# A change to a kernel

A Trainium2 kernel in raw Bass for eight cores. Each change is traced through the code before it is run; then its result is given, and at the end why.

## The inputs

From the reference program:

~~~python
D_MODEL = 1024
BATCH = 4
SEQ = 4096
DEPTH = 1
N_META = 16
MIX_WIDTH = D_MODEL
ATTN_WIDTH = MIX_WIDTH // 2
POOL_WIDTH = MIX_WIDTH - ATTN_WIDTH
ATTN_HEADS = 4
ATTN_VDIM = ATTN_WIDTH // ATTN_HEADS
ATTN_QKDIM = ATTN_VDIM // 2
POOL_WINDOWS = (2, 4, 8, 16)
POOL_GROUPS = len(POOL_WINDOWS)
POOL_GDIM = POOL_WIDTH // POOL_GROUPS
N_EXPERTS = 16
EC_CAPACITY_FACTOR = 2
D_FF_EXPERT = 2816
Q_BLOCK = 128
EPS = 1e-6
IN_WIDTH = 4 * ATTN_HEADS * ATTN_QKDIM + ATTN_WIDTH + POOL_WIDTH
def setup_inputs(seed: int = 0) -> dict:
    key = jax.random.key(seed)
    ks = jax.random.split(key, 16)
    f32 = jnp.float32
    nrm = lambda k, s, sc: jax.random.normal(k, s, f32) * sc
    return {
        "x": jax.random.normal(ks[0], (BATCH, SEQ, D_MODEL), f32),
        "meta_tokens": nrm(ks[1], (N_META, D_MODEL), 1.0),
        "g_mix": 1.0 + nrm(ks[2], (DEPTH, D_MODEL), 0.02),
        "w_in": nrm(ks[3], (DEPTH, D_MODEL, IN_WIDTH), D_MODEL ** -0.5),
        "lam_vecs": nrm(ks[4], (DEPTH, 4, ATTN_QKDIM), 0.1),
        "subln_gain": 1.0 + nrm(ks[5], (DEPTH, ATTN_VDIM), 0.02),
        "pool_w": nrm(ks[6], (DEPTH, POOL_GROUPS, POOL_GDIM, POOL_GDIM), POOL_GDIM ** -0.5),
        "pool_scale": 1.0 + nrm(ks[7], (DEPTH, POOL_WIDTH), 0.02),
        "w_o": nrm(ks[8], (DEPTH, MIX_WIDTH, D_MODEL), MIX_WIDTH ** -0.5),
        "g_ffn": 1.0 + nrm(ks[9], (DEPTH, D_MODEL), 0.02),
        "router_w": nrm(ks[10], (DEPTH, D_MODEL, N_EXPERTS), D_MODEL ** -0.5),
        "w_gate": nrm(ks[11], (DEPTH, N_EXPERTS, D_MODEL, D_FF_EXPERT), D_MODEL ** -0.5),
        "w_up": nrm(ks[12], (DEPTH, N_EXPERTS, D_MODEL, D_FF_EXPERT), D_MODEL ** -0.5),
        "w_down": nrm(ks[13], (DEPTH, N_EXPERTS, D_FF_EXPERT, D_MODEL), D_FF_EXPERT ** -0.5),
        "g_final": 1.0 + nrm(ks[14], (D_MODEL,), 0.02),
    }
~~~

## The kernel

This version passes the check below. Parts that the changes do not touch are left out, as marked.

~~~python
from contextlib import ExitStack
import math
import numpy as np
import ml_dtypes
import concourse.bass as bass
import concourse.mybir as mybir
from concourse.bass_utils import run_bass_kernel_spmd
F32 = mybir.dt.float32
BF16 = mybir.dt.bfloat16
I32 = mybir.dt.int32
ALU = mybir.AluOpType
AF = mybir.ActivationFunctionType
AX = mybir.AxisListType
D = 1024
L = 4112
NT = 33
LP = NT * 128
NE = 16
CAP = 514
FF = 2816
NF = FF // 128
NP = NF // 2
EPS = 1e-6
LAM_INIT = 0.2
SLOT_TILES = [(2, 128), (130, 128), (258, 128), (386, 128), (0, 2)]
NBLK = 33
RING, NSTG = 14, 6
TOTAL = NE * NBLK
STEPS = 88
HALF_BITS = 13
SEG = 4 * 128 + 16
WINDOWS = (2, 4, 8, 16)
CH = 384
NCH = LP // CH
QB = 3
NTO = 16
NXT = 4
HORD = (3, 0, 2, 1)
NPT, NTMP, AV_GAP = 7, 4, 2
CAST_LAG = 9
NACC = 3
class Eng:
    def __init__(self, nc, e):
        self.nc = nc
        self.e = e
        self.passed = {}
    def wait_ge(self, sem, v):
        if v > self.passed.get(sem.num, 0):
            self.passed[sem.num] = v
            self.e.wait_ge(sem, v)
class Sems:
    def __init__(self, nc):
        self.nc = nc
        self.by = {}
    def __getitem__(self, name):
        if name not in self.by:
            self.by[name] = self.nc.alloc_semaphore(name="s_" + name)
        return self.by[name]
def slope(h):
    return 2.0 ** (-2.0 * (h + 1))
# ... lines 61 to 75 left out
    before, inside, after = [], [], []
# ... lines 77 to 93 left out
def exp_order(items):
    todo, out = list(items), []
    while todo:
        k = 1 if len(todo) > 1 and todo[0][0] == "d" and todo[1][0] != "d" else 0
        out.append(todo.pop(k))
        if k:
            out.append(todo.pop(0))
    return out
TILE_STEPS = [("aT", 1, 300, 0), ("aE", 1, 0, 0.4), ("w0", 1, 1024, 0), ("w1", 1, 1024, 0), ("w2", 1, 1024, 0), ("w3", 1, 1024, 0),
# ... lines 103 to 106 left out
DRAIN_STEPS = ["aT", "aE", "w0", "w1", "w2", "w3", "h0", "w4", "w5", "t0", "w6", "t1", "w7", "e0", "h1", "l0", "sq", "l1", "t2", "t3", "e1", "n2"]
DRAIN_NEXT = [("aT", "l2"), ("aE", "l3"), ("w1", "mx"), ("w2", "ex"), ("w4", "sm")]
DRAIN = 100
UNIT_COST = (1.2, 1.2, 1.1, 1.05)
def drain_tiles(slots, a):
    order = []
    for i in range(QB):
        g = NT - QB + i
        for what in DRAIN_STEPS:
            order.append((g, what))
            if i:
                order += [(g - 1, y) for x, y in DRAIN_NEXT if x == what]
    order += [(NT - 1, y) for x, y in DRAIN_NEXT]
    for k, x in enumerate(order):
        slots[a + 13 + k]["tile"].append(x)
# ... lines 122 to 219 left out
    ex, i = divmod(b, NBLK)
# ... lines 221 to 249 left out
def build():
    nc = bass.Bass("TRN2", target_bir_lowering=False)
    S = Sems(nc)
    def din(name, shape, dt=F32):
        return nc.dram_tensor(name, list(shape), dt, kind="ExternalInput").ap()
# ... lines 255 to 278 left out
    validm_d = din("validm", [128, NT])
    vm1_d = din("validm1", [128, NT])
    corr_d = din("pool_corr", [128, 4, 16])
    same_d = din("same_expert", [128, 128])
    sel_d = din("sel", [128, NE])
    orow_d = din("out_rows", [128, NTO], I32)
    out = nc.dram_tensor("out", [128 * NTO, D], F32, kind="ExternalOutput").ap()
    hsum = nc.dram_tensor("hsum", [LP, D], F32, kind="Internal").ap()
    n2d = nc.dram_tensor("n2d", [LP, D], BF16, kind="Internal").ap()
    pTd = nc.dram_tensor("pTd", [512, LP], BF16, kind="Internal").ap()
    pTd_v = pTd.rearrange("(g p) t -> p g t", p=128)
    w_o_v = w_o.rearrange("(c p) n -> p c n", p=128)
    p_order, p_at = proj_units()
# ... lines 292 to 298 left out
    d_of = {i: p for p, i in d_at.items()}
# ... lines 300 to 302 left out
    with ExitStack() as g_:
        def sb(name, shape, dt=F32, es=g_):
            return es.enter_context(nc.sbuf_tensor("sb_" + name, list(shape), dt))
        def ps(name, shape, dt=F32, es=g_):
            return es.enter_context(nc.psum_tensor("ps_" + name, list(shape), dt))
# ... lines 308 to 321 left out
        epsc = sb("epsc", [128, 1])
# ... lines 323 to 327 left out
        P = ps("P", [128, 8, 512])
# ... lines 329 to 337 left out
        with s1:
            KT = sb("KT", [128, 4, LP], BF16, s1)
            QT = sb("QT", [128, 4, LP], BF16, s1)
            Vx = sb("Vx", [128, NT * 520], BF16, s1)
            V = Vx[:].rearrange("p (j h d) -> p j h d", j=NT, h=4)
# ... lines 343 to 345 left out
            with ExitStack() as sa:
# ... lines 347 to 351 left out
                UB = [sb(f"UB{i}", [128, 400], F32, sa) for i in range(6)]
# ... lines 353 to 362 left out
            with ExitStack() as sq_:
                PT = [sb(f"PT{i}", [128, 2, CH], BF16, sq_) for i in range(NPT)]
                tmp = [sb(f"tmp{i}", [128, 2, CH], F32, sq_) for i in range(NTMP)]
                acc = [sb(f"acc{i}", [128, 2, 387], F32, sq_) for i in range(NACC)]
                QZ = [sb(f"QZ{i}", [128, 4, 2, CH], BF16, sq_) for i in range(2)]
# ... lines 368 to 385 left out
        SC = [P[:, 0:2, :], P[:, 2:4, :]]
        OA = P[:, 4:6, :]
        M0, M1 = P[:, 6, :], P[:, 7, :]
        def logits(g):
            return (P[:, 0, :] if g >= NT - QB else M1)[:, 0:NE]
# ... lines 391 to 395 left out
        NCONST = 16 * len(const_loads)
# ... lines 397 to 408 left out
        B = [P[:, i, :] for i in range(8)]
# ... lines 410 to 415 left out
        OH = [sb(f"OH{i}", [128, 3, 128], BF16) for i in range(4)]
        idxv = sb("idxv", [128, 5, 5])
        idxf = sb("idxf", [128, 5])
        idxi = [sb(f"idxi{i}", [128, 5], I32) for i in range(3)]
        gat = [sb(f"gat{i}", [128, 5]) for i in range(3)]
        xg = sb("xg", [128, 5, D], BF16)
        xgT = [sb(f"xgT{i}", [128, 8, 516], BF16) for i in range(2)]
        hidT = sb("hidT", [128, NF, 516], BF16)
        stg = [sb(f"stg{i}", [128, 2048]) for i in range(NSTG)]
        Wr = [sb(f"Wr{i}", [128, 2048], BF16) for i in range(RING)]
        sg = [sb(f"sg{i}", [128, 257]) for i in range(2)]
        yt = [sb(f"yt{i}", [128, D]) for i in range(5)]
        yl = sb("yl", [128, 144])
        NFB = 2 * NSTG
        fb = [stg[i // 2][:, (i % 2) * D:(i % 2 + 1) * D] for i in range(NFB)]
        gfin = sb("gfin", [128, D])
        orow = sb("orow", [128, NTO], I32)
        sqf = Wr[0][:, 0:D]
        ssq3 = sb("ssq3", [128, NTO])
        rstd3 = sb("rstd3", [128, NTO])
        EV = {"act": "evA", "dve": "evD"}
        NEVA = max(n for (k, by, n) in p_at.values() if by == "act")
        NEVD = max(n for (k, by, n) in p_at.values() if by == "dve")
        PRJ = NCH * 15
        def xbank(ex, k):
            return B[(6 * ex + k) % 8]
        def cast_done(E, b):
            sem, n = cast_at[b]
            E.wait_ge(S[sem], n)
        def block_free(E, b):
            ex, i = divmod(b, NBLK)
            if i < 22:
                sem = "ud" if (i % 4 >= 2 if i < 20 else i == 21) else "gd"
                E.wait_ge(S[sem], 44 * ex + (8 * (i // 4) + 8 if i < 20 else 44))
            elif i < 32:
                E.wait_ge(S["wd"], 10 * ex + i - 21)
            else:
                E.wait_ge(S["dn"], 8 * (ex + 1))
        def cast_block(E, e, b, copy):
            E.wait_ge(S["d_w%d" % (b % NSTG)], 16 * (b // NSTG + 1))
            if b >= RING:
                block_free(E, b - RING)
            copy(Wr[b % RING][:], stg[b % NSTG][:]).then_inc(S[cast_at[b][0]], 1)
        def tokens_end(E):
            E.wait_ge(S["aff"], NT)
            E.wait_ge(S["lge"], NT)
            E.wait_ge(S["lgd"], NT)
            E.wait_ge(S["d_h1s"], 16 * NT)
            E.wait_ge(S["d_n2"], 16 * NT)
        def first_pass_end(E):
            E.wait_ge(S["prj"], PRJ)
            E.wait_ge(S["poolmm"], 4 * NCH)
            E.wait_ge(S["evA"], NEVA)
            E.wait_ge(S["evD"], NEVD)
            E.wait_ge(S["pooled"], 4 * NCH)
        def score_free(E, t):
            if t >= 2:
                p = order_s[t - 2]
                if p in d_at:
                    E.wait_ge(S["bi"], d_at[p] + 1)
                else:
                    E.wait_ge(S["ex"], e_at[p] + 1)
        def sync_program(e):
            E = Eng(nc, e)
            def load_x(g):
                if g >= NXT:
                    E.wait_ge(S["nt"], g - NXT + 1)
                e.dma_start(out=xt[g % NXT][:], in_=hx[g * 128:(g + 1) * 128, :]).then_inc(S["d_xt%d" % (g % NXT)], 16)
            def pool_rows_out(c):
                t0 = max(0, c * CH - 8)
                o0 = t0 - (c * CH - 8)
                n = CH + 8 if c == NCH - 1 else CH
                E.wait_ge(S["evA"], p_at[(c, "P", 3)][2])
                E.wait_ge(S["pz"], 9)
                e.dma_start(out=pTd_v[:, :, t0:t0 + n - o0], in_=pTc[c % 2][:, :, o0:n]).then_inc(S["d_ps%d" % (c % 2)], 16)
# ... lines 491 to 495 left out
            def load_w(i):
                if i >= 4:
                    E.wait_ge(S["wcA" if i % 2 else "wcD"], (i - 4) // 2 + 1)
                e.dma_start(out=stgA[i % 4], in_=w_in[i]).then_inc(S["d_ws%d" % (i % 4)], 16)
# ... lines 500 to 524 left out
            for sl in slots_:
                for g, what in sl["tile"]:
# ... lines 527 to 537 left out
                    elif what == "h1":
                        E.wait_ge(S["h1a"], 2 * g + 2)
                        e.dma_start(out=hsum[g * 128:(g + 1) * 128, :], in_=h1t).then_inc(S["d_h1s"], 16)
                    elif what == "n2":
                        E.wait_ge(S["n2b"], g + 1)
                        e.dma_start(out=n2d[g * 128:(g + 1) * 128, :], in_=n2b[:]).then_inc(S["d_n2"], 16)
            tokens_end(E)
            e.dma_start(out=gfin[:], in_=gfin_rep_d).then_inc(S["d_gf"], 16)
            e.dma_start(out=orow[:], in_=orow_d).then_inc(S["d_gf"], 16)
            for b in range(TOTAL):
                if b >= NSTG:
                    cast_done(E, b - NSTG)
                e.dma_start(out=stg[b % NSTG][:], in_=w_blk[b]).then_inc(S["d_w%d" % (b % NSTG)], 16)
            for j in range(NTO):
                E.wait_ge(S["of"], j + 1)
                e.dma_start(out=out[j * 128:(j + 1) * 128, :], in_=fb[j % NFB]).then_inc(S["d_of%d" % (j % NFB)], 16)
            for i in range(NFB):
                E.wait_ge(S["d_of%d" % i], 16 * ((NTO - 1 - i) // NFB + 1))
        def pool_program(e):
            E = Eng(nc, e)
            roots = [0]
            def root(to, frm, eps, done):
                n = frm.shape[1]
                e.tensor_scalar(out=to, in0=frm, scalar1=eps, scalar2=None, op0=ALU.add).then_inc(S["rt0"], 1)
                roots[0] += 1
                E.wait_ge(S["rt0"], roots[0])
                e.tensor_tensor(out=to, in0=to, in1=mhalf[:, 0:n], op=ALU.pow).then_inc(done, 1)
            def rows_scale(g):
                E.wait_ge(S["sqA"], g + 1)
                root(rstdA[:, g:g + 1], ssqA[:, g:g + 1], D * EPS, S["rsA"])
            e.memset(epsc[:], EPS).then_inc(S["pz"], 1)
            e.memset(mhalf[:], -0.5).then_inc(S["pz"], 1)
            for i in range(6):
# ... lines 571 to 584 left out
            def queries(c):
                if c >= 2:
                    E.wait_ge(S["sc"], chunk_end[c - 2])
                for m in range(2):
                    rows = slice(64 * m, 64 * m + 64)
                    e.tensor_copy(out=QZ[c % 2][rows, :, m, :], in_=QT[rows, :, c * CH:(c + 1) * CH]).then_inc(S["qz"], 1)
                    E.wait_ge(S["qz"], 2 * c + m + 1)
# ... lines 592 to 607 left out
            tokens_end(E)
            e.memset(xg[:], 0.0).then_inc(S["mz"], 1)
            e.memset(hidT[:], 0.0).then_inc(S["mz"], 1)
            e.memset(yl[:], 0.0).then_inc(S["mz"], 1)
            E.wait_ge(S["mz"], 3)
            def gather(ex):
                E.wait_ge(S["idx"], ex + 1)
                for st, (s0, ns) in enumerate(SLOT_TILES):
                    if ex:
                        E.wait_ge(S["tr3"], (ex - 1) * 5 + st + 1)
                    e.indirect_dma_start(
                        out=xg[0:ns, st, :], out_offset=None, in_=n2d,
                        in_offset=bass.IndirectOffsetOnAxis(ap=idxi[ex % 3][0:ns, st:st + 1], axis=0),
                    ).then_inc(S["d_g%d" % st], 16)
            def scatter(ex, st, ns):
                e.indirect_dma_start(
                    out=hsum,
                    out_offset=bass.IndirectOffsetOnAxis(ap=idxi[ex % 3][0:ns, st:st + 1], axis=0),
                    in_=yt[st][0:ns, :], in_offset=None, compute_op=ALU.add,
                ).then_inc(S["d_s%d" % st], 16)
            gather(0)
            for ex in range(NE):
                if ex + 1 < NE:
                    gather(ex + 1)
                for st in range(5):
                    E.wait_ge(S["d_s%d" % st], 16 * ex)
                for st, (s0, ns) in enumerate(SLOT_TILES[:4]):
                    E.wait_ge(S["yvA" if st % 2 else "yvD"], 4 * ex + 2 + st // 2 + 1)
                    scatter(ex, st, ns)
                E.wait_ge(S["yvL"], 2 * ex + 2)
                scatter(ex, 4, 2)
            for st in range(5):
                E.wait_ge(S["d_s%d" % st], 16 * NE)
            cast_done(E, TOTAL - 1)
            cast_done(E, TOTAL - 2)
            E.wait_ge(S["d_gf"], 32)
            for j in range(NTO):
                if j >= NFB:
                    E.wait_ge(S["d_of%d" % (j % NFB)], 16 * (j // NFB))
                e.indirect_dma_start(
                    out=fb[j % NFB], out_offset=None, in_=hsum,
                    in_offset=bass.IndirectOffsetOnAxis(ap=orow[:, j:j + 1], axis=0),
                ).then_inc(S["d_hf%d" % (j % NFB)], 16)
        def tensor_program(e):
            E = Eng(nc, e)
            E.wait_ge(S["d_early"], 32)
            def norm_transposes(g):
                bt = (M0, M1)[g % 2].bitcast(BF16).rearrange("p (c n) -> p c n", c=8)
                E.wait_ge(S["nt"], g + 1)
                if g >= 2:
                    E.wait_ge(S["nT"], g - 1)
                for cc in range(8):
                    i = e.transpose(out=bt[:, cc, :], in_=nt[g % 2][:, cc * 128:(cc + 1) * 128], identity=identb[:])
                i.then_inc(S["tr"], 1)
            def unit_bank(u):
                k = p_at[u][0]
                if k >= 6:
                    _, by, n = p_at[p_order[k - 6]]
                    E.wait_ge(S[EV[by]], n)
                return P[:, k % 6, :]
            def pool_products(c):
                for gi in range(4):
                    to = unit_bank((c, "P", gi))
                    E.wait_ge(S["pooled"], 4 * c + gi + 1)
                    e.matmul(to[:, 0:CH], lhsT=pw_b[:, gi, :], rhs=pooled[gi][:], start=True, stop=True).then_inc(S["poolmm"], 1)
# ... lines 673 to 798 left out
            def slots(ex, k, to):
                K = 11 * ex + k
                E.wait_ge(S["bld"], K + 1)
                for jj in range(3):
                    j = 3 * k + jj
                    i = e.matmul(to[:, 0:25], lhsT=OH[K % 4][:, jj, :], rhs=R5[ex % 2][:, j, :, :].rearrange("p a v -> p (a v)"),
                                 start=j == 0, stop=j == NT - 1)
                i.then_inc(S["cmm"], 1)
            def rows_transposed(ex, st, to):
                bt = to[:].bitcast(BF16).rearrange("p (c n) -> p c n", c=8)
                E.wait_ge(S["d_g%d" % st], 16 * (ex + 1))
                if st:
                    E.wait_ge(S["xgT"], 5 * ex + st)
                for cc in range(8):
                    i = e.transpose(out=bt[:, cc, :], in_=xg[:, st, cc * 128:(cc + 1) * 128], identity=identb[:, :])
                i.then_inc(S["tr3"], 1)
# ... lines 815 to 880 left out
            def last_slots(ex):
                E.wait_ge(S["lc"], ex + 1)
                for half in range(2):
                    E.wait_ge(S["yvA"], 4 * ex + 1 + 2 * half)
                    for c4 in range(4):
                        col = (4 * half + c4) * 2
                        i = e.transpose(out=xbank(ex + 1, 4 if half else 7)[:, c4 * 128:(c4 + 1) * 128], in_=yl[:, col:col + 128], identity=identf[:])
                    i.then_inc(S["lt"], 1)
# ... lines 889 to 918 left out
        def vector_program(e):
            E = Eng(nc, e)
            def norm(g):
                E.wait_ge(S["sqA"], g + 1)
                E.wait_ge(S["d_xt%d" % (g % NXT)], 16 * (g // NXT + 1))
                E.wait_ge(S["rsA"], g + 1)
                if g >= 2:
                    E.wait_ge(S["tr"], g - 1)
                e.scalar_tensor_tensor(out=nt[g % 2][:], in0=xt[g % NXT][:], scalar=rstdA[:, g:g + 1], in1=gmix[:], op0=ALU.mult, op1=ALU.mult).then_inc(S["nt"], 1)
# ... lines 928 to 968 left out
            def weight(i):
                E.wait_ge(S["d_ws%d" % (i % 4)], 16 * (i // 4 + 1))
                src = stgA[i % 4].rearrange("p (c n) -> p c n", c=8)
                if i in (0, 4):
                    src = stgA[i % 4].rearrange("p (c h d) -> p c h d", c=8, h=4)
                e.tensor_copy(out=wcasts[i], in_=src).then_inc(S["wcD"], 1)
# ... lines 975 to 982 left out
            def lambdas():
                E.wait_ge(S["d_const"], NCONST)
                lam4 = lam_rep.rearrange("p (i w k) -> p i w k", i=2, w=2)
                e.tensor_tensor(out=lamt[:], in0=lam4[:, :, 0, :], in1=lam4[:, :, 1, :], op=ALU.mult).then_inc(S["lam"], 1)
                E.wait_ge(S["lam"], 1)
                e.tensor_reduce(out=lam2[:], in_=lamt[:], axis=AX.X, op=ALU.add).then_inc(S["lam"], 1)
                e.tensor_copy(out=pw_b[:], in_=pw_f).then_inc(S["pwb"], 1)
            def gains():
                E.wait_ge(S["lamx"], 1)
                e.tensor_tensor(out=neglam[:], in0=lam2[:, 1:2], in1=lam2[:, 0:1], op=ALU.subtract).then_inc(S["lam"], 1)
                E.wait_ge(S["lam"], 3)
                e.tensor_scalar(out=neglam[:], in0=neglam[:], scalar1=-LAM_INIT, scalar2=None, op0=ALU.add).then_inc(S["lam"], 1)
                e.tensor_scalar(out=subln[:], in0=subln[:], scalar1=(1.0 - LAM_INIT) * math.sqrt(128.0), scalar2=None, op0=ALU.mult).then_inc(S["lam"], 1)
                for cc in range(8):
                    e.tensor_scalar(out=rw_g[:, cc, :], in0=rw_f[:, cc, :], scalar1=gffn_col[:, cc:cc + 1], scalar2=32.0, op0=ALU.mult, op1=ALU.mult).then_inc(S["rwg"], 1)
# ... lines 998 to 1032 left out
            def phase_end(k):
                ph = phases[k]
                u = sum(1 for x in unit_phase if x < k)
                A = acc[u % NACC]
# ... lines 1037 to 1207 left out
            def ranks(a, b, n):
                E.wait_ge(S["rt"], n)
                e.scalar_tensor_tensor(out=pos[:, a:b, :], in0=msk[:, a:b, :], scalar=-1001.0, in1=pos[:, a:b, :], op0=ALU.mult, op1=ALU.add).then_inc(S["rt"], 1)
                E.wait_ge(S["rt"], n + 1)
                e.tensor_tensor(out=pos[:, a:b, :], in0=pos[:, a:b, :], in1=basep[:, a:b].unsqueeze(2).to_broadcast([128, b - a, NT]), op=ALU.add).then_inc(S["rt"], 1)
# ... lines 1213 to 1227 left out
            def slot_places(ex):
                n = 2 + 13 * ex + 5
                pe = pos[:, ex, :]
                E.wait_ge(S["vp"], n)
                e.tensor_scalar(out=pb5[:], in0=pe, scalar1=128.0, scalar2=None, op0=ALU.is_ge).then_inc(S["vp"], 1)
                for i in range(2, 6):
                    E.wait_ge(S["vp"], n + i - 1)
                    e.scalar_tensor_tensor(out=pb5[:], in0=pe, scalar=128.0 * i, in1=pb5[:], op0=ALU.is_ge, op1=ALU.add).then_inc(S["vp"], 1)
                E.wait_ge(S["vp"], n + 5)
                if ex:
                    E.wait_ge(S["bld"], 11 * ex)
                e.scalar_tensor_tensor(out=pa[:], in0=pb5[:], scalar=-128.0, in1=pe, op0=ALU.mult, op1=ALU.add).then_inc(S["vp"], 1)
            def slot_values(ex):
                n = 2 + 13 * ex + 11
                E.wait_ge(S["vp"], n)
                e.tensor_tensor(out=eqb[:], in0=iota_s[:, 0:5].unsqueeze(1).to_broadcast([128, NT, 5]),
                                in1=pb5[:].unsqueeze(2).to_broadcast([128, NT, 5]), op=ALU.is_equal).then_inc(S["vp"], 1)
                E.wait_ge(S["vp"], n + 1)
                if ex >= 2:
                    E.wait_ge(S["cmm"], 11 * (ex - 1))
                e.tensor_tensor(out=R5[ex % 2][:], in0=eqb[:].unsqueeze(3).to_broadcast([128, NT, 5, 5]),
                                in1=vals[:].unsqueeze(2).to_broadcast([128, NT, 5, 5]), op=ALU.mult).then_inc(S["vp"], 1)
            def slot_rows(ex, k):
                K = 11 * ex + k
                E.wait_ge(S["vp"], 2 + 13 * ex + 13)
                if K >= 4:
                    E.wait_ge(S["cmm"], K - 3)
                e.tensor_tensor(out=OH[K % 4][:], in0=iota_s[:].unsqueeze(1).to_broadcast([128, 3, 128]),
                                in1=pa[:, 3 * k:3 * k + 3].unsqueeze(2).to_broadcast([128, 3, 128]), op=ALU.is_equal).then_inc(S["bld"], 1)
            def rows_and_gates(ex, frm):
                par = ex % 3
                E.wait_ge(S["cmm"], 11 * (ex + 1))
                if ex:
                    E.wait_ge(S["gt"], 3 * ex)
                e.tensor_copy(out=idxv[:], in_=frm[:, 0:25].rearrange("p (a v) -> p a v", a=5)).then_inc(S["idxv"], 1)
                E.wait_ge(S["idxv"], ex + 1)
                e.scalar_tensor_tensor(out=idxf[:], in0=idxv[:, :, 0], scalar=64.0, in1=idxv[:, :, 1], op0=ALU.mult, op1=ALU.add).then_inc(S["gt"], 1)
                E.wait_ge(S["gt"], 3 * ex + 1)
                if ex >= 3:
                    for st in range(5):
                        E.wait_ge(S["d_s%d" % st], 16 * (ex - 2))
                e.tensor_scalar(out=idxi[par][:], in0=idxf[:], scalar1=0.25, scalar2=None, op0=ALU.add).then_inc(S["idx"], 1)
                e.tensor_tensor(out=gat[par][:], in0=idxv[:, :, 2], in1=idxv[:, :, 3], op=ALU.add).then_inc(S["gt"], 1)
                E.wait_ge(S["gt"], 3 * ex + 2)
                e.tensor_tensor(out=gat[par][:], in0=gat[par][:], in1=idxv[:, :, 4], op=ALU.add).then_inc(S["gt"], 1)
            def rows_in(ex, st, frm):
                s0, ns = SLOT_TILES[st]
                bt = frm[:].bitcast(BF16).rearrange("p (c n) -> p c n", c=8)
                E.wait_ge(S["tr3"], ex * 5 + st + 1)
                if ex >= 2:
                    E.wait_ge(S["ud"], 44 * (ex - 1))
                e.tensor_tensor(out=xgT[ex % 2][:, :, s0:s0 + ns], in0=bt[:, :, 0:ns], in1=gffn_col[:, :].unsqueeze(2).to_broadcast([128, 8, ns]), op=ALU.mult).then_inc(S["xgT"], 1)
            def rows_out(ex, half):
                for st in (0, 2):
                    s0, ns = SLOT_TILES[st]
                    E.wait_ge(S["dn"], 8 * ex + 4 * half + st + 1)
                    if ex:
                        E.wait_ge(S["d_s%d" % st], 16 * ex)
                    e.tensor_scalar(out=yt[st][0:ns, 512 * half:512 * (half + 1)], in0=xbank(ex, 4 + 5 * half + st)[0:ns, 0:512], scalar1=gat[ex % 3][0:ns, st:st + 1], scalar2=None,
                                    op0=ALU.mult).then_inc(S["yvD"], 1)
            def last_slots_copied(ex):
                E.wait_ge(S["dl"], ex + 1)
                if ex:
                    E.wait_ge(S["lt"], 2 * ex)
                e.tensor_copy(out=yl[:, 0:16], in_=xbank(ex, 8)[:, 0:16]).then_inc(S["lc"], 1)
            def last_slots_out(ex):
                for half in range(2):
                    E.wait_ge(S["lt"], 2 * ex + half + 1)
                    if ex:
                        E.wait_ge(S["d_s4"], 16 * ex)
                    e.tensor_scalar(out=yt[4][0:2, 512 * half:512 * (half + 1)], in0=xbank(ex + 1, 4 if half else 7)[0:2, 0:512], scalar1=gat[ex % 3][0:2, 4:5], scalar2=None,
                                    op0=ALU.mult).then_inc(S["yvL"], 1)
            def weights(ex, step):
                b = cast_due.get(("castD", ex * STEPS + step))
                if b is not None:
                    cast_block(E, e, b, lambda o, i: e.tensor_copy(out=o, in_=i))
# ... lines 1304 to 1314 left out
            for ex in range(NE):
                nxt = ex + 1 < NE
                for pl in range(44):
                    p = 44 * ex + pl
                    f, half = divmod(pl, 2)
                    E.wait_ge(S["sil"], p + 1)
                    E.wait_ge(S["ud"], p + 1)
                    e.tensor_tensor(out=hidT[:, f, half * 257:half * 257 + 257], in0=sg[p % 2][:, :], in1=xbank(ex, 2 * (pl % 2) + 1)[:, 0:257], op=ALU.mult).then_inc(S["hid"], 1)
                    weights(ex, pl)
                    if ex and pl == 4:
                        last_slots_out(ex - 1)
                    if nxt:
# ... lines 1327 to 1330 left out
                        elif pl == 2:
                            slot_values(ex + 1)
                        if 3 <= pl < 14:
                            slot_rows(ex + 1, pl - 3)
                        elif pl == 18:
                            rows_and_gates(ex + 1, xbank(ex, 5))
                        elif pl in (31, 34, 37, 40, 43):
                            rows_in(ex + 1, (pl - 31) // 3, xbank(ex, 6))
                E.wait_ge(S["gt"], 3 * (ex + 1))
                for n in range(44):
                    weights(ex, 44 + n)
                    if n == 21:
                        rows_out(ex, 0)
                last_slots_copied(ex)
                rows_out(ex, 1)
            last_slots_out(NE - 1)
            E.wait_ge(S["d_gf"], 32)
            for j in range(NTO):
                E.wait_ge(S["rs3"], j + 1)
                E.wait_ge(S["d_hf%d" % (j % NFB)], 16 * (j // NFB + 1))
                e.scalar_tensor_tensor(out=fb[j % NFB], in0=fb[j % NFB], scalar=rstd3[:, j:j + 1], in1=gfin[:], op0=ALU.mult, op1=ALU.mult).then_inc(S["of"], 1)
        def scalar_program(e):
            E = Eng(nc, e)
            def square(g):
                E.wait_ge(S["d_xt%d" % (g % NXT)], 16 * (g // NXT + 1))
                if g >= 2:
                    E.wait_ge(S["tr"], g - 1)
                e.activation(out=nt[g % 2][:], in_=xt[g % NXT][:], func=AF.Square, accum_out=ssqA[:, g:g + 1]).then_inc(S["sqA"], 1)
            def norm_rows_in(g):
                c = g // QB
                E.wait_ge(S["tr"], g + 1)
                if c >= 2:
                    E.wait_ge(S["prj"], 15 * (c - 1))
                e.activation(out=nT[c % 2][:, :, (g % QB) * 128:(g % QB + 1) * 128], in_=(M0, M1)[g % 2].bitcast(BF16).rearrange("p (c n) -> p c n", c=8),
                             func=AF.Copy).then_inc(S["nT"], 1)
            def weight(i):
                E.wait_ge(S["d_ws%d" % (i % 4)], 16 * (i // 4 + 1))
                src = stgA[i % 4].rearrange("p (c n) -> p c n", c=8)
                dst = wvu[:, :, 768:1024] if i == 3 else wvu[:, :, 256:512]
                if i in (1, 5):
                    src = stgA[i % 4].rearrange("p (c h d) -> p c h d", c=8, h=4)
                    dst = wkq[:, :, i // 4, :, 1, :]
                e.activation(out=dst, in_=src, func=AF.Copy).then_inc(S["wcA"], 1)
            def pool_out(c):
                for gi in range(4):
                    k, by, n = p_at[(c, "P", gi)]
                    E.wait_ge(S["poolmm"], 4 * c + gi + 1)
                    if c >= 2:
                        E.wait_ge(S["d_ps%d" % (c % 2)], 16 * (c // 2))
                    e.activation(out=pTc[c % 2][:, gi, 0:CH], in_=P[:, k % 6, 0:CH], func=AF.Copy, scale=pscale_col[:, gi:gi + 1]).then_inc(S["evA"], 1)
            square(0)
            square(1)
# ... lines 1383 to 1388 left out
            for c in range(NCH):
# ... lines 1390 to 1392 left out
                for h in range(4):
                    k = p_at[(c, "K", h)][0]
                    E.wait_ge(S["prj"], 15 * c + h + 1)
                    e.activation(out=KT[:, h, c * CH:(c + 1) * CH], in_=P[:, k % 6, 0:CH], func=AF.Copy).then_inc(S["evA"], 1)
                if nxt:
                    norm_rows_in(3 * c + 3)
# ... lines 1399 to 1401 left out
                if c == 1:
                    E.wait_ge(S["lam"], 2)
                    e.activation(out=lam2[:], in_=lam2[:], func=AF.Exp).then_inc(S["lamx"], 1)
                    E.wait_ge(S["d_const"], NCONST)
                    e.activation(out=qexp[:], in_=qexp[:], func=AF.Exp).then_inc(S["qf"], 1)
                if c:
                    pool_out(c - 1)
# ... lines 1409 to 1413 left out
                for h in range(4):
                    k = p_at[(c, "Q", h)][0]
                    E.wait_ge(S["prj"], 15 * c + 8 + h + 1)
                    if c == 7 and h == 3:
                        E.wait_ge(S["pwb"], 1)
                        E.wait_ge(S["lam"], 1)
                    e.activation(out=QT[:, h, c * CH:(c + 1) * CH], in_=P[:, k % 6, 0:CH], func=AF.Copy, scale=0.125).then_inc(S["evA"], 1)
                if nxt:
                    norm_rows_in(3 * c + 5)
                for ti in range(QB):
                    k = p_at[(c, "V", ti)][0]
                    E.wait_ge(S["prj"], 15 * c + 12 + ti + 1)
                    if c == 0 and ti == 0:
                        E.wait_ge(S["wcA"], 4)
                        E.wait_ge(S["wcD"], 4)
                    e.activation(out=V[:, QB * c + ti, :, 0:128], in_=P[:, k % 6, :].rearrange("p (h d) -> p h d", h=4), func=AF.Copy).then_inc(S["evA"], 1)
            pool_out(NCH - 1)
            E.wait_ge(S["prj"], PRJ)
            E.wait_ge(S["d_const"], NCONST)
            wide = False
            for t, sl in enumerate(slots_):
                for a in sl["E"]:
# ... lines 1436 to 1442 left out
                    if p["kind"] == "d":
                        k = d_at[order_e[a]]
                        E.wait_ge(S["bi"], k + 1)
                        if p["h"]:
                            e.activation(out=PT[a % NPT][:, :, cols], in_=tmp[k % NTMP][:, :, cols], func=AF.Exp, bias=bias).then_inc(S["ex"], 1)
                        else:
                            e.activation(out=PT[a % NPT][:, :, cols], in_=tmp[k % NTMP][:, :, cols], func=AF.Exp).then_inc(S["ex"], 1)
                    else:
                        E.wait_ge(S["sc"], ts + 1)
                        e.activation(out=PT[a % NPT][:, :, cols], in_=SC[ts % 2][:, :, cols], func=AF.Exp, bias=bias).then_inc(S["ex"], 1)
                for g, what in sl["tile"]:
                    if what == "ex":
# ... lines 1455 to 1459 left out
                        if g:
                            E.wait_ge(S["aff"], g)
                        e.activation(out=lg[:], in_=logits(g), func=AF.Exp, scale=rstd2[:], bias=mx[:], accum_out=se[:]).then_inc(S["lge"], 1)
            tokens_end(E)
            def convert(b):
                cast_block(E, e, b, lambda o, i: e.activation(out=o, in_=i, func=AF.Copy))
            def rows_out(ex, half):
                E.wait_ge(S["gt"], 3 * (ex + 1))
                for st in (1, 3):
                    s0, ns = SLOT_TILES[st]
                    E.wait_ge(S["dn"], 8 * ex + 4 * half + st + 1)
                    if ex:
                        E.wait_ge(S["d_s%d" % st], 16 * ex)
                    e.activation(out=yt[st][:, 512 * half:512 * (half + 1)], in_=xbank(ex, 4 + 5 * half + st)[:, 0:512], func=AF.Copy, scale=gat[ex % 3][:, st:st + 1]).then_inc(S["yvA"], 1)
            def weights(ex, step):
                b = cast_due.get(("castA", ex * STEPS + step))
                if b is not None:
                    convert(b)
            for b in range(RING):
                convert(b)
            for ex in range(NE):
                for pl in range(44):
                    p = 44 * ex + pl
                    E.wait_ge(S["gd"], p + 1)
                    if p >= 2:
                        E.wait_ge(S["hid"], p - 1)
                    e.activation(out=sg[p % 2][:, :], in_=xbank(ex, 2 * (pl % 2))[:, 0:257], func=AF.Silu).then_inc(S["sil"], 1)
                    weights(ex, pl)
                for n in range(44):
                    weights(ex, 44 + n)
                    if n == 21:
                        rows_out(ex, 0)
                rows_out(ex, 1)
            for j in range(NTO):
                E.wait_ge(S["d_hf%d" % (j % NFB)], 16 * (j // NFB + 1))
                if j:
                    E.wait_ge(S["rm3"], j)
                e.activation(out=sqf, in_=fb[j % NFB], func=AF.Square, accum_out=ssq3[:, j:j + 1]).then_inc(S["rm3"], 1)
                E.wait_ge(S["rm3"], j + 1)
                e.activation(out=rstd3[:, j:j + 1], in_=ssq3[:, j:j + 1], func=AF.Ln, bias=epsc[:], scale=1.0 / D).then_inc(S["rl3"], 1)
                E.wait_ge(S["rl3"], j + 1)
                e.activation(out=rstd3[:, j:j + 1], in_=rstd3[:, j:j + 1], func=AF.Exp, scale=-0.5).then_inc(S["rs3"], 1)
        with nc.Block() as block:
            @block.tensor
            def _(e):
                tensor_program(e)
            @block.vector
            def _(e):
                vector_program(e)
            @block.scalar
            def _(e):
                scalar_program(e)
            @block.gpsimd
            def _(e):
                pool_program(e)
            @block.sync
            def _(e):
                sync_program(e)
# ... lines 1518 to 1561 left out
_NC_CACHE = {}
def _get_nc():
    if 0 not in _NC_CACHE:
        _NC_CACHE[0] = build()
    return _NC_CACHE[0]
# ... lines 1567 to 1584 left out
def _prep_inputs(x, meta_tokens, g_mix, w_in, lam_vecs, subln_gain, pool_w, pool_scale, w_o,
# ... lines 1586 to 1604 left out
    for core in range(8):
        b = core // 2
        hx = np.zeros((LP, D), np.float32)
        hx[:16] = meta
        hx[16:L] = x[b]
        m = dict(shared)
        m["out_rows"] = np.ascontiguousarray(16 + 128 * NTO * (core % 2) + 128 * np.arange(NTO, dtype=np.int32)[None, :]
                                             + np.arange(128, dtype=np.int32)[:, None])
        m["hx"] = hx
        in_maps.append(m)
    return in_maps
def kernel(x, meta_tokens, g_mix, w_in, lam_vecs, subln_gain, pool_w, pool_scale, w_o,
           g_ffn, router_w, w_gate, w_up, w_down, g_final):
    in_maps = _prep_inputs(x, meta_tokens, g_mix, w_in, lam_vecs, subln_gain, pool_w, pool_scale, w_o,
                           g_ffn, router_w, w_gate, w_up, w_down, g_final)
    nc = _get_nc()
    res = run_bass_kernel_spmd(nc, in_maps, core_ids=list(range(8)))
    outs = [np.concatenate([np.asarray(res.results[2 * b + i]["out"], dtype=np.float32) for i in range(2)]) for b in range(4)]
    return np.stack(outs, axis=0)
~~~

## The check

Each version is built for the chip and then run in the instruction-level simulator with its race detector on. The run must end, and the outputs must be finite and agree with the reference within bounds. A version can fail by a data race, a semaphore race, a deadlock, NaN or inf, wrong values, a read of memory that it has not written, or a refusal by the build. The simulator fills memory that was never written with NaN and refuses most reads of bytes that still belong to an earlier tile.

## Change 1, to the kernel above

~~~diff
--- before.py
+++ after.py
@@ -282,6 +282,7 @@
     same_d = din("same_expert", [128, 128])
     sel_d = din("sel", [128, NE])
     orow_d = din("out_rows", [128, NTO], I32)
+    obase_d = din("out_base", [128, 1])
     out = nc.dram_tensor("out", [128 * NTO, D], F32, kind="ExternalOutput").ap()
     hsum = nc.dram_tensor("hsum", [LP, D], F32, kind="Internal").ap()
     n2d = nc.dram_tensor("n2d", [LP, D], BF16, kind="Internal").ap()
@@ -426,11 +427,20 @@
         sg = [sb(f"sg{i}", [128, 257]) for i in range(2)]
         yt = [sb(f"yt{i}", [128, D]) for i in range(5)]
         yl = sb("yl", [128, 144])
-        NFB = 2 * NSTG
-        fb = [stg[i // 2][:, (i % 2) * D:(i % 2 + 1) * D] for i in range(NFB)]
+        free_rows = xg[:, 1:5, :].rearrange("p s n -> p (s n)").bitcast(F32)
+        free_cols = xgT[NE % 2][:].rearrange("p c n -> p (c n)")[:, 0:4096].bitcast(F32)
+        fb = [r[:, i * D:(i + 1) * D] for r in (free_rows, free_cols) for i in range(2)]
+        fb += [stg[i // 2][:, (i % 2) * D:(i % 2 + 1) * D] for i in range(2 * NSTG)]
         gfin = sb("gfin", [128, D])
         orow = sb("orow", [128, NTO], I32)
-        sqf = Wr[0][:, 0:D]
+        obase = sb("obase", [128, 1])
+        orel = sb("orel", [128, 5])
+        obelow = sb("obelow", [128, 5])
+        oidx = sb("oidx", [128, 5], I32)
+        sqf = xg[:, 0, :]
+        ssq4 = sb("ssq4", [128, 2, 5])
+        ssq5 = sb("ssq5", [128, 5])
+        rstd5 = sb("rstd5", [128, 5])
         ssq3 = sb("ssq3", [128, NTO])
         rstd3 = sb("rstd3", [128, NTO])
         EV = {"act": "evA", "dve": "evD"}
@@ -544,15 +554,15 @@
             tokens_end(E)
             e.dma_start(out=gfin[:], in_=gfin_rep_d).then_inc(S["d_gf"], 16)
             e.dma_start(out=orow[:], in_=orow_d).then_inc(S["d_gf"], 16)
+            e.dma_start(out=obase[:], in_=obase_d).then_inc(S["d_gf"], 16)
             for b in range(TOTAL):
                 if b >= NSTG:
                     cast_done(E, b - NSTG)
                 e.dma_start(out=stg[b % NSTG][:], in_=w_blk[b]).then_inc(S["d_w%d" % (b % NSTG)], 16)
             for j in range(NTO):
                 E.wait_ge(S["of"], j + 1)
-                e.dma_start(out=out[j * 128:(j + 1) * 128, :], in_=fb[j % NFB]).then_inc(S["d_of%d" % (j % NFB)], 16)
-            for i in range(NFB):
-                E.wait_ge(S["d_of%d" % i], 16 * ((NTO - 1 - i) // NFB + 1))
+                e.dma_start(out=out[j * 128:(j + 1) * 128, :], in_=fb[j]).then_inc(S["d_of"], 16)
+            E.wait_ge(S["d_of"], 16 * NTO)
         def pool_program(e):
             E = Eng(nc, e)
             roots = [0]
@@ -625,29 +635,47 @@
                     out_offset=bass.IndirectOffsetOnAxis(ap=idxi[ex % 3][0:ns, st:st + 1], axis=0),
                     in_=yt[st][0:ns, :], in_offset=None, compute_op=ALU.add,
                 ).then_inc(S["d_s%d" % st], 16)
+            def sums_in(ex):
+                for st, (s0, ns) in enumerate(SLOT_TILES):
+                    e.indirect_dma_start(
+                        out=yt[st][0:ns, :], out_offset=None, in_=hsum,
+                        in_offset=bass.IndirectOffsetOnAxis(ap=idxi[ex % 3][0:ns, st:st + 1], axis=0),
+                    ).then_inc(S["d_y%d" % st], 16)
             gather(0)
             for ex in range(NE):
                 if ex + 1 < NE:
                     gather(ex + 1)
                 for st in range(5):
                     E.wait_ge(S["d_s%d" % st], 16 * ex)
-                for st, (s0, ns) in enumerate(SLOT_TILES[:4]):
-                    E.wait_ge(S["yvA" if st % 2 else "yvD"], 4 * ex + 2 + st // 2 + 1)
-                    scatter(ex, st, ns)
-                E.wait_ge(S["yvL"], 2 * ex + 2)
-                scatter(ex, 4, 2)
-            for st in range(5):
-                E.wait_ge(S["d_s%d" % st], 16 * NE)
-            cast_done(E, TOTAL - 1)
-            cast_done(E, TOTAL - 2)
-            E.wait_ge(S["d_gf"], 32)
+                if ex < NE - 1:
+                    for st, (s0, ns) in enumerate(SLOT_TILES[:4]):
+                        E.wait_ge(S["yvA" if st % 2 else "yvD"], 4 * ex + 2 + st // 2 + 1)
+                        scatter(ex, st, ns)
+                    E.wait_ge(S["yvL"], 2 * ex + 2)
+                    scatter(ex, 4, 2)
+                else:
+                    sums_in(ex)
+            E.wait_ge(S["d_gf"], 48)
             for j in range(NTO):
-                if j >= NFB:
-                    E.wait_ge(S["d_of%d" % (j % NFB)], 16 * (j // NFB))
+                if j < 2:
+                    E.wait_ge(S["tr3"], 5 * NE)
+                elif j < 4:
+                    E.wait_ge(S["ud"], 44 * (NE - 1))
+                else:
+                    cast_done(E, TOTAL - NSTG + (j - 4) // 2)
                 e.indirect_dma_start(
-                    out=fb[j % NFB], out_offset=None, in_=hsum,
+                    out=fb[j], out_offset=None, in_=hsum,
                     in_offset=bass.IndirectOffsetOnAxis(ap=orow[:, j:j + 1], axis=0),
-                ).then_inc(S["d_hf%d" % (j % NFB)], 16)
+                ).then_inc(S["d_hf%d" % (j // 2)], 16)
+            E.wait_ge(S["oi"], 3)
+            E.wait_ge(S["d_of"], 16 * NTO)
+            for st, (s0, ns) in enumerate(SLOT_TILES):
+                E.wait_ge(S["oz"], st + 1)
+                e.indirect_dma_start(
+                    out=out, out_offset=bass.IndirectOffsetOnAxis(ap=oidx[0:ns, st:st + 1], axis=0),
+                    in_=yt[st][0:ns, :], in_offset=None, bounds_check=128 * NTO - 1, oob_is_err=False,
+                ).then_inc(S["d_oz"], 16)
+            E.wait_ge(S["d_oz"], 16 * 5)
         def tensor_program(e):
             E = Eng(nc, e)
             E.wait_ge(S["d_early"], 32)
@@ -1285,6 +1313,38 @@
                         E.wait_ge(S["d_s%d" % st], 16 * ex)
                     e.tensor_scalar(out=yt[st][0:ns, 512 * half:512 * (half + 1)], in0=xbank(ex, 4 + 5 * half + st)[0:ns, 0:512], scalar1=gat[ex % 3][0:ns, st:st + 1], scalar2=None,
                                     op0=ALU.mult).then_inc(S["yvD"], 1)
+            def rows_finished(ex, half):
+                for st in range(4):
+                    E.wait_ge(S["dn"], 8 * ex + 4 * half + st + 1)
+                    E.wait_ge(S["d_y%d" % st], 16)
+                    part = yt[st][:, 512 * half:512 * (half + 1)]
+                    e.scalar_tensor_tensor(out=part, in0=xbank(ex, (9 if half else 4) + st)[:, 0:512], scalar=gat[ex % 3][:, st:st + 1], in1=part,
+                                           op0=ALU.mult, op1=ALU.add).then_inc(S["yvA" if st % 2 else "yvD"], 1)
+            def last_slots_finished(ex):
+                E.wait_ge(S["d_y4"], 16)
+                for half in range(2):
+                    E.wait_ge(S["lt"], 2 * ex + half + 1)
+                    part = yt[4][0:2, 512 * half:512 * (half + 1)]
+                    e.scalar_tensor_tensor(out=part, in0=xbank(ex + 1, 4 if half else 7)[0:2, 0:512], scalar=gat[ex % 3][0:2, 4:5], in1=part,
+                                           op0=ALU.mult, op1=ALU.add).then_inc(S["yvL"], 1)
+            def result_rows(ex):
+                E.wait_ge(S["d_gf"], 48)
+                E.wait_ge(S["gt"], 3 * ex + 1)
+                e.tensor_scalar(out=orel[:], in0=idxf[:], scalar1=obase[:, 0:1], scalar2=None, op0=ALU.subtract).then_inc(S["oi"], 1)
+                E.wait_ge(S["oi"], 1)
+                e.tensor_scalar(out=obelow[:], in0=orel[:], scalar1=0.0, scalar2=8192.25, op0=ALU.is_lt, op1=ALU.mult).then_inc(S["oi"], 1)
+                E.wait_ge(S["oi"], 2)
+                e.scalar_tensor_tensor(out=oidx[:], in0=orel[:], scalar=0.25, in1=obelow[:], op0=ALU.add, op1=ALU.add).then_inc(S["oi"], 1)
+            def result(j):
+                E.wait_ge(S["rs3"], j // 4 + 1)
+                E.wait_ge(S["d_hf%d" % (j // 2)], 32)
+                e.scalar_tensor_tensor(out=fb[j], in0=fb[j], scalar=rstd3[:, j:j + 1], in1=gfin[:], op0=ALU.mult, op1=ALU.mult).then_inc(S["of"], 1)
+            def last_squares(a, b, n):
+                E.wait_ge(S["rm4"], n)
+                e.tensor_tensor(out=ssq5[:, a:b], in0=ssq4[:, 0, a:b], in1=ssq4[:, 1, a:b], op=ALU.add).then_inc(S["rq4"], 1)
+            def last_result(st, ns, n):
+                E.wait_ge(S["rs4"], n)
+                e.scalar_tensor_tensor(out=yt[st][0:ns, :], in0=yt[st][0:ns, :], scalar=rstd5[0:ns, st:st + 1], in1=gfin[0:ns, :], op0=ALU.mult, op1=ALU.mult).then_inc(S["oz"], 1)
             def last_slots_copied(ex):
                 E.wait_ge(S["dl"], ex + 1)
                 if ex:
@@ -1334,21 +1394,34 @@
                             slot_rows(ex + 1, pl - 3)
                         elif pl == 18:
                             rows_and_gates(ex + 1, xbank(ex, 5))
+                            if ex + 1 == NE - 1:
+                                result_rows(ex + 1)
                         elif pl in (31, 34, 37, 40, 43):
                             rows_in(ex + 1, (pl - 31) // 3, xbank(ex, 6))
                 E.wait_ge(S["gt"], 3 * (ex + 1))
-                for n in range(44):
-                    weights(ex, 44 + n)
-                    if n == 21:
-                        rows_out(ex, 0)
-                last_slots_copied(ex)
-                rows_out(ex, 1)
-            last_slots_out(NE - 1)
-            E.wait_ge(S["d_gf"], 32)
-            for j in range(NTO):
-                E.wait_ge(S["rs3"], j + 1)
-                E.wait_ge(S["d_hf%d" % (j % NFB)], 16 * (j // NFB + 1))
-                e.scalar_tensor_tensor(out=fb[j % NFB], in0=fb[j % NFB], scalar=rstd3[:, j:j + 1], in1=gfin[:], op0=ALU.mult, op1=ALU.mult).then_inc(S["of"], 1)
+                if nxt:
+                    for n in range(44):
+                        weights(ex, 44 + n)
+                        if n == 21:
+                            rows_out(ex, 0)
+                    last_slots_copied(ex)
+                    rows_out(ex, 1)
+                else:
+                    for n in range(44):
+                        weights(ex, 44 + n)
+                    for j in range(8):
+                        result(j)
+                    rows_finished(ex, 0)
+                    for j in range(8, NTO):
+                        result(j)
+                    last_slots_copied(ex)
+                    rows_finished(ex, 1)
+            last_slots_finished(NE - 1)
+            last_squares(0, 4, 8)
+            for st in range(4):
+                last_result(st, 128, 1)
+            last_squares(4, 5, 10)
+            last_result(4, 2, 2)
         def scalar_program(e):
             E = Eng(nc, e)
             def square(g):
@@ -1478,6 +1551,7 @@
             for b in range(RING):
                 convert(b)
             for ex in range(NE):
+                nxt = ex + 1 < NE
                 for pl in range(44):
                     p = 44 * ex + pl
                     E.wait_ge(S["gd"], p + 1)
@@ -1487,18 +1561,39 @@
                     weights(ex, pl)
                 for n in range(44):
                     weights(ex, 44 + n)
-                    if n == 21:
+                    if nxt and n == 21:
                         rows_out(ex, 0)
-                rows_out(ex, 1)
+                if nxt:
+                    rows_out(ex, 1)
+            E.wait_ge(S["tr3"], 5 * NE)
             for j in range(NTO):
-                E.wait_ge(S["d_hf%d" % (j % NFB)], 16 * (j // NFB + 1))
+                E.wait_ge(S["d_hf%d" % (j // 2)], 32)
                 if j:
                     E.wait_ge(S["rm3"], j)
-                e.activation(out=sqf, in_=fb[j % NFB], func=AF.Square, accum_out=ssq3[:, j:j + 1]).then_inc(S["rm3"], 1)
-                E.wait_ge(S["rm3"], j + 1)
-                e.activation(out=rstd3[:, j:j + 1], in_=ssq3[:, j:j + 1], func=AF.Ln, bias=epsc[:], scale=1.0 / D).then_inc(S["rl3"], 1)
-                E.wait_ge(S["rl3"], j + 1)
-                e.activation(out=rstd3[:, j:j + 1], in_=rstd3[:, j:j + 1], func=AF.Exp, scale=-0.5).then_inc(S["rs3"], 1)
+                e.activation(out=sqf, in_=fb[j], func=AF.Square, accum_out=ssq3[:, j:j + 1]).then_inc(S["rm3"], 1)
+                if j % 4 == 3:
+                    E.wait_ge(S["rm3"], j + 1)
+                    e.activation(out=rstd3[:, j - 3:j + 1], in_=ssq3[:, j - 3:j + 1], func=AF.Ln, bias=epsc[:], scale=1.0 / D).then_inc(S["rl3"], 1)
+                    E.wait_ge(S["rl3"], j // 4 + 1)
+                    e.activation(out=rstd3[:, j - 3:j + 1], in_=rstd3[:, j - 3:j + 1], func=AF.Exp, scale=-0.5).then_inc(S["rs3"], 1)
+            E.wait_ge(S["rm3"], NTO)
+            for half in range(2):
+                for st in range(4):
+                    E.wait_ge(S["yvA" if st % 2 else "yvD"], 4 * (NE - 1) + 2 * half + st // 2 + 1)
+                    if half or st:
+                        E.wait_ge(S["rm4"], 4 * half + st)
+                    e.activation(out=sqf[:, 0:512], in_=yt[st][:, 512 * half:512 * (half + 1)], func=AF.Square, accum_out=ssq4[:, half, st:st + 1]).then_inc(S["rm4"], 1)
+            def root(a, b, ns, n):
+                E.wait_ge(S["rq4"], n)
+                e.activation(out=rstd5[0:ns, a:b], in_=ssq5[0:ns, a:b], func=AF.Ln, bias=epsc[0:ns], scale=1.0 / D).then_inc(S["rl4"], 1)
+                E.wait_ge(S["rl4"], n)
+                e.activation(out=rstd5[0:ns, a:b], in_=rstd5[0:ns, a:b], func=AF.Exp, scale=-0.5).then_inc(S["rs4"], 1)
+            for half in range(2):
+                E.wait_ge(S["yvL"], 2 * (NE - 1) + half + 1)
+                E.wait_ge(S["rm4"], 8 + half)
+                e.activation(out=sqf[0:2, 0:512], in_=yt[4][0:2, 512 * half:512 * (half + 1)], func=AF.Square, accum_out=ssq4[0:2, half, 4:5]).then_inc(S["rm4"], 1)
+            root(0, 4, 128, 1)
+            root(4, 5, 2, 2)
         with nc.Block() as block:
             @block.tensor
             def _(e):
@@ -1610,6 +1705,7 @@
         m = dict(shared)
         m["out_rows"] = np.ascontiguousarray(16 + 128 * NTO * (core % 2) + 128 * np.arange(NTO, dtype=np.int32)[None, :]
                                              + np.arange(128, dtype=np.int32)[:, None])
+        m["out_base"] = np.full((128, 1), 16 + 128 * NTO * (core % 2), np.float32)
         m["hx"] = hx
         in_maps.append(m)
     return in_maps
~~~

### Trace

1. Hunks in order.
- `din("out_base", [128, 1])`: new DRAM input.
- Buffers: `fb` becomes 16 slots, from `xg[:, 1:5]`, `xgT[NE % 2]` and `stg`. `sqf` moves from `Wr[0]` to `xg[:, 0, :]`. New are `obase`, `orel`, `obelow`, `oidx`, `ssq4`, `ssq5`, `rstd5`.
- SP: a third load on `d_gf`; output stores share `d_of`.
- Pool: expert 15 runs `sums_in` instead of scatters; final gathers use `d_hf0..7`; five bounded scatters go into `out` on `d_oz`.
- DVE: `rows_finished`, `last_slots_finished`, `result_rows`, `result`, `last_squares`, `last_result`, and a new order in expert 15.
- ACT: no `rows_out` in expert 15, roots in groups of four, squares into `ssq4`, and `root`.
- Host: `out_base` filled with 16 + 2048·(core % 2).

2. Do the `fb` shapes fit? `xg[:, 1:5, :]` is 4·1024 bf16 = 8192 bytes = 2048 fp32, two slots. `xgT[0]` flattens to 8·516 = 4128, cut to 4096 bf16 = 2048 fp32, two slots. `stg` gives 12. The total is 16 = `NTO`, and starts are 4-byte multiples.

3. Are those bytes free when Pool gathers into them?
- j = 0, 1 wait `tr3` ≥ 80, the fifth transpose of expert 15 being 15·5 + 5.
- j = 2, 3 wait `ud` ≥ 660, every up-product of experts 0 to 14. `xgT[0]` was last used by expert 14, and `rows_in` reuses a buffer on the same count, `44 * (ex - 1)`.
- j = 4 waits for the cast of block 522, and 522 % 6 = 0, so `stg[0]`. j = 15 waits for 527, `stg[5]`. SP loads nothing after 527.

These gathers land in dead bytes. `sqf` (slot 0 of `xg`) is guarded on ACT by `E.wait_ge(S["tr3"], 5 * NE)`.

4. Does `sums_in(15)` read `hsum` while accumulates are in flight? Before it, Pool waits each `d_s` ≥ 240, which is 15 scatters of 16. The DMA page of the Trainium skill asks for exactly that: the full completion count before a dependent DMA. `idxi[0]` was ready at `idx` ≥ 16, waited in `gather(15)`. The same `d_s` waits free `yt`, so its overwrite is ordered.

5. `yvA` changes its incrementing engine: ACT makes 4·15 = 60 counts, then DVE makes 61 to 64 by wait value. (Correction: two per half per expert for each of `yvA` and `yvD`, so 4 per expert for each; 60 each is right.) Could DVE's 61st arrive before ACT's 60th? DVE waits `d_y1`, issued by Pool after `d_s` ≥ 240, and scatter 14 waited `yvA` ≥ 4·14 + 2 + 1 + 1 = 60 for st = 3. The chain orders them.

6. PSUM banks of expert 15: `xbank(15, k)` = (90 + k) % 8. Half 0 with k = 4..7 gives 6, 7, 0, 1; half 1 with k = 9..12 gives 3, 4, 5, 6. Old formula `4 + 5 * half + st` gives the same. `last_slots` waits `yvA` ≥ 61 and writes `xbank(16, 7)` = bank 7, which is st = 1 of half 0, read by then. At 63 it writes bank 4, st = 1 of half 1, also read. PE's own down waits are left out, but the counts they can see are unchanged.

7. Can the new DVE order deadlock? `result(0)` waits `rs3` ≥ 1 before `rows_finished(15, 0)`. ACT needs `d_hf`; Pool needs casts 522 to 527. Their `block_free` targets are 508 to 513, that is i = 13 to 18 of expert 15, waited on `ud` or `gd`, never on `wd` or `dn`. All the DVE and ACT casts precede the results. ACT's sixteen squares need nothing from DVE beyond those casts. So PE may stall on a bank until DVE returns, but nothing in that chain waits for PE's down half 1. The loop does not close.

8. Counts in the tail: `rm3` reaches j before square j; `rl3`, `rs3` go 1 to 4; `result(15)` waits 4. `d_hf7` receives two gathers, 32. `d_of` reaches 256 and only the full value is waited. `oi` is 3, `oz` reaches 5, `d_oz` 80. `d_gf` has three loads and every wait says 48. All agree.

9. Output indices: `result_rows(15)` waits `gt` ≥ 46, the first `gt` increment of expert 15, which is the write of `idxf`. For core 0 and row 16, `orel` = 0, `oidx` = 0. For row 15, −1 + 0.25 + 8192.25 is beyond 2047, so the bound drops it; row 2064 gives 2048, dropped too. The lowest negative, −2064, gives about 6128, dropped. The Trainium skill does not say how the bound treats completion; the arithmetic itself is right. The scatter follows `d_of` ≥ 256, so plain stores of the same rows have landed.

10. Who writes each byte of the small new buffers before its first read?
- `ssq4` columns 0 to 3: `accum_out=ssq4[:, half, st:st + 1]` covers 128 partitions, both halves. `last_squares(0, 4, 8)` waits `rm4` ≥ 8: complete.
- `ssq4` column 4: its only writer is `accum_out=ssq4[0:2, half, 4:5]`, two partitions, since `SLOT_TILES[4]` has `ns` = 2.
- The reader is `last_squares(4, 5, 10)`: `in0=ssq4[:, 0, a:b], in1=ssq4[:, 1, a:b]`, all 128 partitions, column 4.

Does any line fill partitions 2 to 127 there? `ssq4` is a name new in this diff, and its uses in the diff are those lines; Pool's memsets after `tokens_end` cover `xg`, `hidT` and `yl` only. No unseen older line can name it. So the addition reads 126 partitions of each half that this tensor never received.

11. Does the garbage reach the output? `root(4, 5, 2, 2)` takes `ssq5[0:2, 4:5]` and `last_result(4, 2, 2)` takes `rstd5[0:2, 4:5]`, so partitions 2 to 127 of `ssq5` are dropped, and VectorE partitions are independent lanes. The values of `out` stay right. The check, however, judges the read itself: the bytes are either untouched (NaN fill) or left from a buffer of the closed `s1` scope, which lay in the same space. The printed lines do not fix which.

12. Other partial tiles: `yt[4]` is gathered, updated, squared and scattered on `[0:2]` throughout; `epsc[0:ns]` is written in full; `obase`, `orel`, `obelow` and `oidx` are full-height. Only column 4 of `ssq4` disagrees in partition span.

13. Weighing: reuse of `xg`, `xgT` and `stg`, the shared `yvA`, the banks and the new waiting order all hold. One fault is left and it lies on every schedule: `last_squares(4, 5, 10)` reads partitions 2 to 127 that nothing wrote under that name. It should be met near the end of the run as a read of unwritten or stale memory. A NaN report is the nearby alternative, and a pass is possible only if stale bytes there go unremarked.

Verdict before the run: it reads memory that it has not written, or goes out of bounds (chance of passing: 22 in 100).

### Result

The version read memory that it had not written, or went out of bounds.

~~~text
RuntimeError: Attempt to read data for sbuf tensor sb_ssq4 (id: 172) accessed memory that's potentially conflicting with
  - sb_nt0 (line 306, 
~~~

## Trying a fix

Step 10 found this fault: the read of `sb_ssq4` is `last_squares(4, 5, 10)`, and the bytes still belong to the earlier `sb_nt0`, where the message is cut. The addition has to keep to the two partitions written and used; filling the rest would only add dead data.

~~~diff
--- before.py
+++ after.py
@@ -1340,7 +1340,7 @@
                 E.wait_ge(S["d_hf%d" % (j // 2)], 32)
                 e.scalar_tensor_tensor(out=fb[j], in0=fb[j], scalar=rstd3[:, j:j + 1], in1=gfin[:], op0=ALU.mult, op1=ALU.mult).then_inc(S["of"], 1)
-            def last_squares(a, b, n):
+            def last_squares(a, b, ns, n):
                 E.wait_ge(S["rm4"], n)
-                e.tensor_tensor(out=ssq5[:, a:b], in0=ssq4[:, 0, a:b], in1=ssq4[:, 1, a:b], op=ALU.add).then_inc(S["rq4"], 1)
+                e.tensor_tensor(out=ssq5[0:ns, a:b], in0=ssq4[0:ns, 0, a:b], in1=ssq4[0:ns, 1, a:b], op=ALU.add).then_inc(S["rq4"], 1)
             def last_result(st, ns, n):
                 E.wait_ge(S["rs4"], n)
@@ -1418,8 +1418,8 @@
                     rows_finished(ex, 1)
             last_slots_finished(NE - 1)
-            last_squares(0, 4, 8)
+            last_squares(0, 4, 128, 8)
             for st in range(4):
                 last_result(st, 128, 1)
-            last_squares(4, 5, 10)
+            last_squares(4, 5, 2, 10)
             last_result(4, 2, 2)
         def scalar_program(e):
~~~

Column 4 is now read on partitions 0 and 1, which the two squares write before `rm4` reaches 10, and `root(4, 5, 2, 2)` reads just those of `ssq5`. No count or buffer size changes. What remains is a fault behind the first: the five bounded scatters into `out` had not yet run, and they are unordered among themselves. Their rows are distinct and the earlier scatters into `hsum` ran the same way, so a pass is likely. Chance of passing: 86 in 100.

The patched version passed the check.

The run confirms that a two-partition sum closes the refused read and that the tail then ends with right values; the patched version was not run on a chip. It cures the fault and gives up no overlap. Zeroing column 4 of `ssq4` on all partitions, ordered before its two squares, should also serve; that was not run. The forecast's "had not yet run" was not shown: besides `oi` 3 and the full `d_of`, scatters 0 to 3 wait only for `oz` 1 to 4, whose instructions DVE issues before `last_squares(4, 5, 10)`.

## Why change 1 failed

The deciding rule is the checker's, stated in the check above: most reads of bytes that still belong to an earlier tensor are refused, and this one was, although its result on those partitions is not used. Before the change nothing summed two halves of a short tile; every use of `yt[4]` kept to its two rows.

On a chip the result would stand: `root(4, 5, 2, 2)` and `last_result(4, 2, 2)` use partitions 0 and 1 only, and the VectorE page of the Trainium skill gives each partition an independent lane with no cross-lane path. Not run.

The trace in hindsight. Step 10 decided it and holds. Step 11 left open whether the bytes were unwritten or stale; the message settles stale. It also holds that the unused lanes never reach `out`.

Recounted and right: `ud` 660, `tr3` 80, cast blocks 522 to 527 and their `block_free` targets 508 to 513, `gt` 46, and the banks in step 6. Step 6 on PE's waits and step 7 on its progress rested on left-out lines; the patched version, with the same order, supports them in the simulator only.

To carry over. When a shared helper is called for full tiles and for a short last tile, compare the partition span of each call's reads with the span its writer filled, even where the extra lanes are never used.
